# A change to a kernel

A Trainium2 kernel in Tile. Each change is traced through the code before it is run; then its result is given, and at the end why.

## The inputs

From the reference program:

~~~python
D_MODEL = 1024
BATCH = 1
SEQ = 512
DEPTH = 2
CHUNK = 64
LEFT_CHUNKS = 8
BAND = (LEFT_CHUNKS + 1) * CHUNK
HEAD_DIM = 64
N_HEADS_A = 8
N_HEADS_C = 8
WIDTH_A = N_HEADS_A * HEAD_DIM
WIDTH_C = N_HEADS_C * HEAD_DIM
POOL_WINDOWS = (2, 4, 8, 16)
N_POOL_GROUPS = 4
POOL_GROUP_DIM = 128
WIDTH_B = N_POOL_GROUPS * POOL_GROUP_DIM
REL_CLIP = 128
N_REL = 2 * REL_CLIP + 1
N_BRANCHES = 3
D_FF = 2816
Q_BLOCK = 128
N_MOD = 9
EPS = 1e-6
NEG_INF = -1e30
SPLIT_SIZES = (WIDTH_A, WIDTH_A, WIDTH_A, WIDTH_B, WIDTH_C, WIDTH_C, WIDTH_C, N_HEADS_C, N_BRANCHES * D_MODEL)
D_IN = sum(SPLIT_SIZES)
SPLIT_POINTS = tuple(int(p) for p in np.cumsum(SPLIT_SIZES)[:-1])
kernel_name = "hybrid_chunk_causal_encoder"
_drawn_inputs = setup_inputs
def setup_inputs(seed: int = 0) -> dict:
    key = jax.random.key(seed)
    ks = jax.random.split(key, 18)
    nrm = lambda k, shape, s: jax.random.normal(k, shape, jnp.float32) * s
    return {
        "x": nrm(ks[0], (BATCH, SEQ, D_MODEL), 1.0),
        "c": nrm(ks[1], (BATCH, D_MODEL), 1.0),
        "w_ada": nrm(ks[2], (DEPTH, D_MODEL, N_MOD * D_MODEL), 0.5 * D_MODEL ** -0.5),
        "b_ada": nrm(ks[3], (DEPTH, N_MOD * D_MODEL), 0.02),
        "norm_gain": 1.0 + nrm(ks[4], (DEPTH, 3, D_MODEL), 0.05),
        "ffn_w_gate": nrm(ks[5], (DEPTH, 2, D_MODEL, D_FF), D_MODEL ** -0.5),
        "ffn_w_up": nrm(ks[6], (DEPTH, 2, D_MODEL, D_FF), D_MODEL ** -0.5),
        "ffn_w_down": nrm(ks[7], (DEPTH, 2, D_FF, D_MODEL), D_FF ** -0.5),
        "w_in": nrm(ks[8], (DEPTH, D_MODEL, D_IN), D_MODEL ** -0.5),
        "qk_gain": 1.0 + nrm(ks[9], (DEPTH, 4, HEAD_DIM), 0.05),
        "rel_bias": nrm(ks[10], (DEPTH, N_HEADS_A, N_REL), 0.5),
        "forget_bias": 1.0 + 3.0 * jax.random.uniform(ks[11], (DEPTH, N_HEADS_C), jnp.float32),
        "w_pool": nrm(ks[12], (DEPTH, N_POOL_GROUPS, POOL_GROUP_DIM, POOL_GROUP_DIM), POOL_GROUP_DIM ** -0.5),
        "pool_scale": 1.0 + nrm(ks[13], (DEPTH, WIDTH_B), 0.05),
        "w_branch": nrm(ks[14], (DEPTH, N_BRANCHES, WIDTH_A, D_MODEL), WIDTH_A ** -0.5),
        "w_out": nrm(ks[15], (DEPTH, D_MODEL, D_MODEL), D_MODEL ** -0.5),
    }
def setup_inputs(seed=0):
    import zlib
    import numpy as np
    out = dict(_drawn_inputs(seed))
    spreads = {}
    factors = {'norm_gain': 2.765, 'qk_gain': 8.0, 'rel_bias': 4.331, 'pool_scale': 5.154}
    for name, (base, spread) in spreads.items():
        noise = np.random.default_rng([zlib.crc32(name.encode()), seed]).standard_normal(out[name].shape)
        drawn = base * np.exp(spread * noise) if base else spread * noise
        out[name] = __import__('jax').numpy.asarray(drawn.astype(out[name].dtype))
    for name, factor in factors.items():
        out[name] = (out[name] * factor).astype(out[name].dtype)
    return out
~~~

## The kernel

This version passes the check below. Parts that the changes do not touch are left out, as marked.

~~~python
import contextlib
import numpy as np
import concourse.bass as bass
import concourse.tile as tile
from concourse import mybir
from concourse.masks import make_identity
F32 = mybir.dt.float32
F32R = mybir.dt.float32r
I32 = mybir.dt.int32
AF = mybir.ActivationFunctionType
ALU = mybir.AluOpType
AX = mybir.AxisListType
P = 128
T = 512
D = 1024
KD = D // P
FF = 2816
KF = FF // P
L = 2
H = 8
HD = 64
NT = T // P
EPS = 1e-6
NEG = -1e30
BIG = 3.0e38
WINDOWS = (2, 4, 8, 16)
FVOFF = (0, 128, 384, 768)
FVLEN = 1280
def encoder_kernel(tc, xT, c, w_ada, b_ada, gains, w_gate, w_up, w_down, w_qkv, w_f, w_ubg,
# ... lines 30 to 32 left out
    def open_pool(**kw):
        p = tc.tile_pool(**kw)
        pools.append(p)
        return p.__enter__()
# ... lines 37 to 39 left out
    dr = open_pool(name="dr", bufs=1, space=bass.MemoryType.DRAM)
    mm = nc.tensor.matmul
    uid = [0]
    NB, NRAW = 17, 2
    def nm(s):
        uid[0] += 1
        return f"{s}_{uid[0]}"
    def st(shape, dt, tag, bufs):
        return sb.tile(shape, dt, tag=tag, bufs=bufs, name=nm(tag))
    def acc(shape=(P, T)):
        return ps.tile(list(shape), F32, tag="acc", bufs=4, name=nm("acc"))
    def mmt(shape=(P, T)):
        return ps.tile(list(shape), F32, tag="mm", bufs=4, name=nm("mm"))
    def blk(tag, dt=F32R):
        bufs = {"xv": 4, "v2": 4, "b": NB}[tag]
        return st([P, 2, T], dt, tag, bufs)
    def t1(cols=T):
        return st([P, cols], F32, "t1", 2)
    def t2(cols=T):
        return st([P, cols], F32, "t2", 3)
# ... lines 60 to 62 left out
    class Task:
        def __init__(self, due, fn, group=None):
            self.due, self.fn, self.group = due, fn, group
        def run(self):
            fn, self.fn = self.fn, None
            if fn is not None:
                fn()
    def later(delay, fn, group=None):
        t = Task(pe[0] + delay, fn, group)
        tasks.append(t)
        return t
    def poll(everything=False, group=None):
        if polling[0]:
            return
        polling[0] = True
        while True:
            ready = [t for t in tasks if t.fn is None or everything or t.due <= pe[0]
                     or (group is not None and t.group == group)]
            if not ready:
                break
            t = min(ready, key=lambda z: z.due)
            tasks.remove(t)
            t.run()
        polling[0] = False
    def triple(o, lh, ll, rh, rl, start, stop):
        poll()
        mm(o, lh, rh, start=start, stop=False)
        mm(o, lh, rl, start=False, stop=False)
        mm(o, ll, rh, start=False, stop=stop)
        pe[0] += 3.0 * max(o.shape[-1], 256) / T
    def add_product(o, lefts, rights, start):
        for k, ((lh, ll), (rh, rl)) in enumerate(zip(lefts, rights)):
            poll()
            mm(o, lh, rh, start=start and k == 0, stop=False, skip_group_check=True)
            mm(o, lh, rl, start=False, stop=False, skip_group_check=True)
            mm(o, ll, rh, start=False, stop=k == 3, skip_group_check=True)
            pe[0] += 3.0 * HALF / T
    ident = cp.tile([P, P], F32, name="ident")
    make_identity(nc, ident)
    ones = cp.tile([P, P], F32, name="ones")
    nc.vector.memset(ones, 1.0)
    silc = [st([P, D], F32, "b", NB)]
    sil_dram = dr.tile([1, D], F32, name="sil_dram")
    crow = st([1, D], F32, "b", NB)
    nc.scalar.dma_start(crow, c)
    nc.scalar.activation(crow, crow, AF.Silu)
    x_blocks, squares, crows = [], [], []
    for b in range(4):
        xb = blk("xv", F32)
        nc.sync.dma_start(xb, xT[:, 2 * b:2 * b + 2, :])
        x_blocks.append(xb)
        sq = st([P, 2, T], F32, "wlo" if b else "whi", 3)
        for a in range(2):
            nc.scalar.activation(sq[:, a, :], xb[:, a, :], AF.Square)
        squares.append(sq)
        if b < 2:
            pc = mmt()
            mm(pc, ones[0:1, :], crow[:, b * T:(b + 1) * T], start=True, stop=True)
            crows.append(pc)
    for b, pc in enumerate(crows):
        nc.scalar.copy(silc[0][:, b * T:(b + 1) * T], pc)
    badac = cp.tile([P, L, 9, KD], F32, name="badac")
    nc.sync.dma_start(badac, b_ada)
    gainc = cp.tile([P, L, 3, KD], F32, name="gainc")
    nc.sync.dma_start(gainc, gains)
    qkgc = cp.tile([P, L, 4], F32, name="qkgc")
    psc = cp.tile([P, L, 4], F32, name="psc")
    fbc = cp.tile([H, L], F32, name="fbc")
    icnt = cp.tile([P, 4, 16], F32, name="icnt")
    cmask = cp.tile([P, P], F32, name="cmask")
    nc.gpsimd.memset(cmask, 0.0)
    nc.gpsimd.affine_select(cmask, cmask, pattern=[[-1, P]], base=0, channel_multiplier=1,
                            compare_op=ALU.is_ge, fill=NEG)
    qg8 = cp.tile([P, L, 4], F32, name="qg8")
    def late_inputs():
        for tile_, src in ((qkgc, qk_gain), (psc, pool_scale), (fbc, fbias), (icnt, inv_cnt)):
            nc.sync.dma_start(tile_, src)
        nc.sync.dma_start(sil_dram, crow)
        nc.vector.tensor_scalar(qg8, qkgc, HD ** -0.5, None, op0=ALU.mult)
    hhi = cp.tile([P, KD, T], F32R, name="hhi")
    hlo = cp.tile([P, KD, T], F32R, name="hlo")
    x_dram = dr.tile([4, P, 2 * T], F32, name="x_dram")
    fv_dram = [dr.tile([H, FVLEN], F32, name=f"fv_dram{l}") for l in range(L)]
    th_dram = [dr.tile([3, 4, P, 2 * T], F32, name=f"th_dram{l}") for l in range(L)]
    u_dram = [dr.tile([4, P, T], F32, name=f"u_dram{l}") for l in range(L)]
    last = {}
    @contextlib.contextmanager
    def after(what):
        if what in last:
            with tc.issue_after(last[what]):
                yield
        else:
            yield
    modc = cp.tile([P, L, 9, KD], F32, name="modc")
    apre = cp.tile([P, L, 3, KD], F32, name="apre")
    def mod_step(l, j, d, tag="raw"):
        raw = st([P, D], F32, tag, {"v2": 4, "raw": NRAW, "b": NB}[tag])
        with after("dma"):
            nc.sync.dma_start(raw, w_ada[l, j, d])
        m = modc[:, l, j, d:d + 1]
        with after("norm"):
            dot = nc.vector.tensor_tensor_reduce(out=raw, in0=raw, in1=silc[0], scale=1.0,
                                                 scalar=badac[:, l, j, d:d + 1], op0=ALU.mult, op1=ALU.add,
# ... lines 166 to 180 left out
    def mod_pop():
        if mod_ptr[0] < len(mod_queue):
            mod_step(*mod_queue[mod_ptr[0]], mod_tag[0])
            mod_ptr[0] += 1
    def mod_need(l, j):
        while mod_ptr[0] < min(len(mod_queue), (l * 9 + j + 1) * 8 - 16):
            mod_pop()
    MOD_RATE = [1.0]
# ... lines 189 to 192 left out
    def behind(engine):
        if engine in gate:
            with tc.issue_after(gate[engine]):
                yield
        else:
            yield
    def side_work(side=True):
        if quiet[0] > 0:
            quiet[0] -= 1
            if quiet[0] == 0:
                gate.clear()
        elif side and in_ffn[0] and mod_tag[0] != "raw":
            mod_credit[0] += MOD_RATE[0]
            while mod_credit[0] >= 1.0:
                mod_credit[0] -= 1.0
                mod_pop()
    def wchunk(src, shape, side=True, spare=None, lo_eng=None, keep=False):
        lo_eng = lo_eng or nc.vector
        side_work(side)
        raw = st([P] + list(shape), F32, *(("b", NB) if spare else ("raw", NRAW)))
        last["dma"] = nc.sync.dma_start(raw, src).ins
        if spare == "ptb":
            both = st([P, 2] + list(shape), F32R, "ptb", 2)
            hi, lo = both[:, 0], both[:, 1]
        elif spare == "b":
            hi = st([P] + list(shape), F32R, "b", NB)
            lo = st([P] + list(shape), F32R, "b", NB)
        else:
            hi = st([P] + list(shape), F32R, "whi", 3)
            lo = st([P] + list(shape), F32R, "wlo", 3)
        with behind("scalar"):
            nc.scalar.copy(hi, raw)
        with behind("vector"):
            lo_eng.tensor_tensor(lo, raw, hi.bitcast(F32), op=ALU.subtract)
# ... lines 227 to 241 left out
    def rsqrt(v, n):
        return list(rsqrt_steps(v, n))[-1]
    def xd(d):
        return x_blocks[d // 2][:, d % 2, :]
    HALF = T // 2
    class Norm:
        def __init__(self, l, s, xtag):
            self.l, self.s, self.xtag = l, s, xtag
            self.ssum = st([P, T], F32, "ssum", 1)
            self.xa = [None] * 4
            self.work = [None, None]
            self.state = [0, 0]
            self.pieces = [[], []]
# ... lines 255 to 285 left out
        def back(self, hs, bank):
            self.back_start(hs, bank)
            while self.pieces[hs]:
                self.pieces[hs].pop(0)()
# ... lines 290 to 298 left out
            def piece(d):
                b = modc[:, self.l, 3 * self.s, d:d + 1]
                t = self.xa[d // 2][:, d % 2, cols]
                nc.vector.tensor_tensor(t, rb, t, op=ALU.mult)
                hi = hhi[:, d, cols]
                a_ins = nc.scalar.activation(hi, t, AF.Identity, bias=b)
                v_ins = nc.vector.scalar_tensor_tensor(hlo[:, d, cols], t, b, hi.bitcast(F32),
                                                       op0=ALU.add, op1=ALU.subtract)
                gate["scalar"], gate["vector"] = a_ins.ins, v_ins.ins
                last["norm"] = v_ins.ins
# ... lines 309 to 311 left out
    def split_to(hi, lo, src):
        nc.scalar.copy(hi, src)
        nc.vector.tensor_tensor(lo, src, hi.bitcast(F32), op=ALU.subtract)
# ... lines 315 to 321 left out
        def go(part, j, chunks):
            _, cols, accs = part
            for c, hi, lo in chunks:
                for kk in range(2):
                    a, b, x, y = lhs_rhs(hi[:, kk, :], lo[:, kk, :], 2 * c + kk, j)
                    triple(accs[j], a, b, x[:, cols], y[:, cols], start=(c == 0 and kk == 0),
                           stop=(c == nch - 1 and kk == 1))
# ... lines 329 to 350 left out
    def residual_tail(d, hs, acc_j, gate, nxt):
        cols = slice(0, T) if hs is None else slice(hs * HALF, (hs + 1) * HALF)
        x = xd(d)[:, cols]
        nc.vector.scalar_tensor_tensor(x, acc_j, gate, x, op0=ALU.mult, op1=ALU.add)
        if nxt is not None:
            nxt.norm.sq(d, hs)
            if d == KD - 1 and hs == 0:
                later(FRONT, lambda: nxt.norm.front(0, mmt))
                later(BACK, lambda: nxt.norm.back_start(0, mmt))
    FRONT, BACK, FRONT1, BACK1 = 8, 24, 16, 28
    FRONT2, BACK2 = 16, 28
    STEP = 3
    T_FIRST, T_STEP = 40, 16
    FIRST, SECOND = slice(0, HALF), slice(HALF, T)
    def minus(o, a, b):
        nc.vector.tensor_tensor(o, a, b, op=ALU.subtract)
    class Blocks:
        def __init__(self, xa=None, bias=None):
            self.xa, self.bias = xa, bias
            self.full, self.parts = [None] * 4, [None] * 4
            one = ((self.h, 0), (self.h, 2), (self.t1_t3, 0), (self.split, 0))
            two = ((self.t2_t4, 0), (self.split, 2))
            self.todo = [lambda fn=fn, i=i + m: fn(i) for steps in (one, two) for m in range(2) for fn, i in steps]
        def schedule(self, start, step):
            count = len(self.todo)
            for i in range(count):
                later(start + step * i, lambda i=i: self.todo.pop(0)() if len(self.todo) == count - i else None)
        def finish(self):
            while self.todo:
                self.todo.pop(0)()
        def h(self, q):
            if self.xa is None:
                self.full[q] = blk("v2", F32)
                k = slice(2 * q, 2 * q + 2)
                nc.vector.tensor_tensor(self.full[q], hhi[:, k, :].bitcast(F32), hlo[:, k, :].bitcast(F32), op=ALU.add)
            else:
                self.full[q] = self.xa[q]
                for a in range(2):
                    t = self.full[q][:, a, :]
                    nc.scalar.activation(t, t, AF.Identity, bias=self.bias[:, 2 * q + a:2 * q + a + 1])
        def t1_t3(self, m):
            b1, b2 = self.full[m], self.full[m + 2]
            minus(b1[:, :, FIRST], b1[:, :, SECOND], b1[:, :, FIRST])
            minus(b1[:, :, SECOND], b2[:, :, SECOND], b1[:, :, SECOND])
        def t2_t4(self, m):
            b1, b2 = self.full[m], self.full[m + 2]
            minus(b2[:, :, SECOND], b2[:, :, SECOND], b1[:, :, FIRST])
            minus(b2[:, :, FIRST], b2[:, :, FIRST], b2[:, :, SECOND])
        def split(self, q):
            self.parts[q] = blk("b"), blk("b")
            split_to(*self.parts[q], self.full[q])
        def operand(self, name):
            if name[0] == "B":
                k0 = 4 * (int(name[1]) - 1)
                cols = (FIRST, SECOND)[int(name[2]) - 1]
                return [(hhi[:, k0 + k, cols], hlo[:, k0 + k, cols]) for k in range(4)]
            q0, cols = {"T1": (0, FIRST), "T3": (0, SECOND), "T4": (2, FIRST), "T2": (2, SECOND)}[name]
            return [tuple(part[:, k % 2, cols] for part in self.parts[q0 + k // 2]) for k in range(4)]
    def seven(srcs, blocks, bank):
# ... lines 410 to 445 left out
        go(x, "S3", "T3", False)
        nc.scalar.copy(c[:, 3], x)
        go(w, "S4", "B22", False)
        tens(c[:, 1], w, c[:, 1], ALU.add)
# ... lines 450 to 452 left out
    def apply(parts, func, **kw):
        o = t1(T)
        n = T // len(parts)
        for i, p in enumerate(parts):
            nc.scalar.activation(o[:, i * n:(i + 1) * n], p, func, **kw)
        return o
    class Ffn:
        def __init__(self, l, s):
            self.l, self.s, self.ms = l, s, 2 * s
            self.norm = None
        def gate_up(self, which, n, **kw):
            return wchunk((w_gate, w_up)[which][self.l, self.s, n], (KD, P), **kw)
        def prefetch(self, xtag):
            mod_need(self.l, 3 * self.ms + 1)
            self.norm = Norm(self.l, self.ms, xtag)
        def prefetch_weights(self):
            self.pre = [self.gate_up(0, 0, spare="ptb"), self.gate_up(1, 0, spare="ptb"), self.gate_up(0, 1, spare="b")]
        def unit(self, o, w, cols=slice(0, T), ks=range(KD)):
            for k in ks:
                triple(o[:, cols], w[0][:, k, :], w[1][:, k, :], hhi[:, k, cols], hlo[:, k, cols],
                       k == 0, k == KD - 1)
        def act(self, n, pg, pu, sg=None):
            if sg is None:
                sg = apply([pg], AF.Silu)
            pr = t2(T)
            parts = pu if isinstance(pu, list) else [pu]
            m = T // len(parts)
            for i, p in enumerate(parts):
                cols = slice(i * m, (i + 1) * m)
                nc.vector.tensor_tensor(pr[:, cols], p, sg[:, cols], op=ALU.mult)
            a = blk("b")
            split_to(a[:, 0, :], a[:, 1, :], pr)
            return a
        def run(self, nxt):
# ... lines 487 to 490 left out
            for part, (f0, nf) in enumerate(parts):
                acts = []
                n = 0
                if part == 0 and self.norm is None:
                    acts = self.start()
                    n = 3
                    blocks = Blocks()
                elif part == 0:
                    g0, u0, g1 = self.pre
                    pg, pu, pg1 = mmt(), mmt(), mmt()
                    for hs in range(2):
                        self.norm.back(hs, acc if hs else mmt)
                        cols = slice(hs * HALF, (hs + 1) * HALF)
                        if hs == 0:
                            later(FRONT1, lambda: self.norm.front(1, acc))
                            later(BACK1, lambda: self.norm.back(1, acc))
                        for k in range(KD):
                            self.unit(pg, g0, cols, (k,))
                            self.unit(pu, u0, cols, (k,))
                        self.unit(pg1, g1, cols)
                    u1 = self.gate_up(1, 1)
                    acts.append(self.act(0, pg, pu))
                    pu1 = mmt()
                    self.unit(pu1, u1)
                    acts.append(self.act(1, pg1, pu1))
                    n = 2
                    blocks = Blocks(self.norm.xa, modc[:, l, 3 * ms])
                if part == 0:
                    blocks.schedule(T_FIRST, T_STEP)
                elif part == 1:
                    blocks.finish()
                MOD_RATE[0] = 0.0 if part else 1.0
                while part and n < nf:
                    both = [apply(p, AF.Silu)
                            for p in seven([w_gate[l, s, f0 + n + i] for i in range(2)], blocks, acc)]
                    ups = seven([w_up[l, s, f0 + n + i] for i in range(2)], blocks, mmt)
                    for i, sg in enumerate(both):
                        acts.append(self.act(n + i, None, ups[i], sg))
                    n += 2
                while n < nf:
                    g = self.gate_up(0, f0 + n)
                    u = self.gate_up(1, f0 + n)
                    pg, pu = mmt(), mmt()
                    self.unit(pg, g)
                    self.unit(pu, u)
                    acts.append(self.act(n, pg, pu))
                    n += 1
                mod_need(l, 3 * ms + 2)
                MOD_RATE[0] = 1.9 if l == 0 and s == 0 else 1.2
                for c0 in (0, T):
                    def src(c):
                        r0 = (f0 + 2 * c) * P
                        return w_down[l, s, r0:r0 + 2 * P, c0:c0 + T].rearrange("(k p) c -> p k c", p=P)
                    def ops(hi, lo, kt, j):
                        return (hi[:, j * P:(j + 1) * P], lo[:, j * P:(j + 1) * P],
                                acts[kt][:, 0, :], acts[kt][:, 1, :])
                    last = part == len(parts) - 1
                    if last and c0 == 0 and nxt is not None:
                        nxt.prefetch("v2")
                        mod_tag[0] = "raw"
                    split = last and c0 > 0
                    hook = None
                    if split:
                        hook = nxt.prefetch_weights if nxt is not None else (lambda: None)
                    for j, hs, o in k_outer(src, nf // 2, ops, hook):
                        d = c0 // P + j
                        residual_tail(d, hs, o, modc[:, l, 3 * ms + 2, d:d + 1], nxt if last else None)
                        if last and nxt is None:
                            cols = slice(0, T) if hs is None else slice(hs * HALF, (hs + 1) * HALF)
                            nc.sync.dma_start(out[:, d, cols], xd(d)[:, cols])
        def start(self):
            l = self.l
# ... lines 563 to 567 left out
            gate["vector"] = fold.ins
            pv = mmt((P, NT))
            for t in range(NT):
                mm(pv[:, t:t + 1], ssum[:, t * P:(t + 1) * P], ones[:, 0:1], start=True, stop=True)
# ... lines 572 to 577 left out
            for t in range(NT):
                if t % 2:
                    nc.scalar.activation(dg[:, t, :], ident, AF.Copy, scale=r[:, t:t + 1])
                else:
                    gate["vector"] = nc.vector.tensor_scalar(dg[:, t, :], ident, r[:, t:t + 1], None, op0=ALU.mult).ins
            rb = mmt()
            mm(rb, ones, dg.rearrange("p a b -> p (a b)"), start=True, stop=True)
            pgs = [(acc(), acc()), (acc(), acc()), (mmt(), mmt())]
            with behind("vector"):
                ready = [mod_step(l, 1, 0, "v2")]
            gate.clear()
            def h(d):
                t = t1(T)
                scaled = nc.vector.tensor_tensor(t, rb, xd(d), op=ALU.mult).ins
                a, b = apre[:, l, 0, d:d + 1], modc[:, l, 0, d:d + 1]
                nc.scalar.activation(hhi[:, d, :], t, AF.Identity, scale=a, bias=b)
                tb = mmt()
                nc.scalar.activation(tb, t, AF.Identity, scale=a, bias=b)
                nc.vector.tensor_tensor(hlo[:, d, :], tb, hhi[:, d, :].bitcast(F32), op=ALU.subtract)
# ... lines 597 to 601 left out
            def product(d, w):
                for n in range(3):
                    for which in range(2):
                        i = 3 * which + n
                        triple(pgs[n][which], w[0][:, i, :], w[1][:, i, :], hhi[:, d, :], hlo[:, d, :],
                               d == 0, d == KD - 1)
            for d in range(KD):
                w = wchunk(w_first[d], (6, P), side=False, lo_eng=nc.gpsimd)
                h(d)
                product(d, w)
# ... lines 612 to 615 left out
    def qkv_chunk(l, col, c, **kw):
        return wchunk(w_qkv[l, 2 * c * P:(2 * c + 2) * P, col * T:(col + 1) * T]
                      .rearrange("(k p) c -> p k c", p=P), (2, T), **kw)
    def proj(l, col, evac):
        accs = [acc() for _ in range(NT)]
        def three(t, k, hi, lo):
            tk = slice(t * P, (t + 1) * P)
            triple(accs[t], hhi[:, k, tk], hlo[:, k, tk], hi, lo, k == 0, k == KD - 1)
# ... lines 624 to 637 left out
        def __init__(self, tag, res):
            self.tag, self.res, self.sums = tag, res, None
            res.extend([None] * NT)
        def sum_tile(self):
            if self.sums is None:
                self.sums = st([P, NT, T], F32, "ptb", 2)
            return self.sums
        def done(self, t):
            b = st([P, H, 2, HD], F32R, self.tag, 4)
            a3 = self.sums[:, t, :].rearrange("p (h d) -> p h d", h=H)
            for odd in range(2):
                split_to(b[:, odd::2, odd, :], b[:, odd::2, 1 - odd, :], a3[:, odd::2, :])
            self.res[t] = b
        def begin(self):
            pass
    class Keys:
        def __init__(self, gcol, is_q, res):
            self.gcol, self.is_q, self.res = gcol, is_q, res
            self.lows = []
            self.sums = None
        def sum_tile(self):
            if self.sums is None:
                self.sums = st([P, NT, T], F32, "ptb", 2)
                self.ss = st([P, NT, H], F32, "qss", 2)
            return self.sums
        def done(self, t, a=None):
            a = self.sums[:, t, :] if a is None else a
            sq = t2(T)
            nc.scalar.activation(sq, a, AF.Square)
            nc.vector.tensor_reduce(self.ss[:, t, :], sq.rearrange("p (h d) -> p h d", h=H), axis=AX.X, op=ALU.add)
        def evac(self, t, a):
            nc.scalar.copy(self.sum_tile()[:, t, :], a)
            self.done(t, a)
# ... lines 671 to 673 left out
            def first():
                v = st([P, NT * H], F32, "nt_v32", 2)
                nc.vector.tensor_scalar(v, ss.rearrange("p t h -> p (t h)"), 1.0 / HD, EPS,
                                        op0=ALU.mult, op1=ALU.add)
                norm_of["steps"] = rsqrt_steps(v, NT * H)
                next(norm_of["steps"])
            def step():
                norm_of["r"] = next(norm_of["steps"])
            def scale(t):
                q3 = qn[:, t, :].rearrange("p (h d) -> p h d", h=H)
                r = norm_of["r"][:, t * H:(t + 1) * H].unsqueeze(2).to_broadcast([P, H, HD])
                nc.vector.tensor_tensor(q3, q3, r, op=ALU.mult)
# ... lines 686 to 712 left out
            def ready(p):
                if len(todo) >= 4 - p:
                    if heads[0] < (Q_GATE if is_q else K_GATE)[p]:
                        later(8, lambda: ready(p))
                    else:
                        while len(todo) >= 4 - p:
                            todo.pop(0)()
            for p in range(4):
                later(TURN + 12 * p, lambda p=p: ready(p))
    def proj_qk(l, col, keys):
        yield from proj(l, col, keys.evac)
        keys.begin()
    def split_chunk(raw):
        hi, lo = st([P, 2, T], F32R, "whi", 3), st([P, 2, T], F32R, "wlo", 3)
        with behind("scalar"):
            nc.scalar.copy(hi, raw)
        with behind("vector"):
            nc.vector.tensor_tensor(lo, raw, hi.bitcast(F32), op=ALU.subtract)
        return hi, lo
    def qkv_raw(l, col, kh, c, tag):
        side_work()
        raw = st([P, 2, T], F32, tag, {"b": NB, "raw": NRAW}[tag])
        r0 = (4 * kh + 2 * c) * P
        src = w_qkv[l, r0:r0 + 2 * P, col * T:(col + 1) * T].rearrange("(k p) c -> p k c", p=P)
        last["dma"] = nc.sync.dma_start(raw, src).ins
        return raw
# ... lines 739 to 743 left out
        def bank(name):
            if name not in banks:
                banks[name] = [(mmt if name == "y" else acc)() for _ in two]
            return banks[name]
# ... lines 748 to 765 left out
        def copy_out(name, out, t0, done=False):
            for t in two:
                nc.scalar.copy(out.sum_tile()[:, t0 + t, :], banks[name][t])
                if done:
                    out.done(t0 + t)
        def add_out(name, out, t0):
            for t in two:
                s = out.sum_tile()[:, t0 + t, :]
                nc.vector.tensor_tensor(s, banks[name][t], s, op=ALU.add)
                out.done(t0 + t)
        def p1():
            if pre is None:
                kept["a11"] = [qkv_raw(l, cols[0], 0, c, "b") for c in two]
                product("x", lambda c: split_chunk(kept["a11"][c]), "B11", True)
            else:
                kept["a11"] = [p[2] for p in pre[:2]]
                product("x", lambda c: pre[c][:2], "B11", True)
            copy_out("x", first, 0)
        def p2():
            def left(c):
                if pre is not None:
                    return kept["a12"][c]
                raw = qkv_raw(l, cols[0], 1, c, "raw")
                parts = split_chunk(raw)
                if "s2" in kept:
                    minus(kept["s2"][c], raw, kept["s2"][c])
                    kept["s4"] = kept["s2"]
                return parts
            product("y", left, "B21", True)
            add_out("y", first, 0)
        def left5(c):
                if "ready" in kept and c == 0:
                    return kept["ready"]
                a21 = qkv_raw(l, cols[1], 0, c, "b")
                a22 = qkv_raw(l, cols[1], 1, c, "raw")
                s1 = st([P, 2, T], F32, "b", NB)
                nc.vector.tensor_tensor(s1, a21, a22, op=ALU.add)
                kept["a21"].append(a21)
                kept["s1"].append(s1)
                return split_chunk(s1)
        def prep5():
            kept["ready"] = left5(0)
        def p5():
            product("w", left5, "T1", True)
            copy_out("w", second, 2)
        def p6():
            kept["s2"] = kept["s1"]
            def left(c):
                minus(kept["s2"][c], kept["s1"][c], kept["a11"][c])
                return split_chunk(kept["s2"][c])
            product("x", left, "T2", False)
            copy_out("x", first, 2)
        def p7():
            def left(c):
                minus(kept["a11"][c], kept["a11"][c], kept["a21"][c])
                return split_chunk(kept["a11"][c])
            product("x", left, "T3", False)
            add_out("x", second, 2)
        def p3():
            def left(c):
                if "s4" in kept:
                    return split_chunk(kept["s4"][c])
                raw = qkv_raw(l, cols[0], 1, c, "raw")
                minus(kept["s2"][c], raw, kept["s2"][c])
                return split_chunk(kept["s2"][c])
            product("w", left, "B22", False)
            add_out("w", first, 2)
        def p4():
            product("x", lambda c: split_chunk(qkv_raw(l, cols[1], 1, c, "raw")), "T4", False)
            copy_out("x", second, 0, True)
# ... lines 836 to 847 left out
    TURN = 52
    PACE = 5
    Q_GATE, K_GATE = (2, 2, 4, 4), (6, 6, 8, 8)
    def finish_turns(upto=3):
        for todo in turns:
            while len(todo) >= 4 - upto:
                todo.pop(0)()
    def forget(l):
        raw = st([P, KD, H], F32, "wf", 1)
        nc.sync.dma_start(raw, w_f[l])
        f2 = st([P, KD, 40], F32R, "ssum", 1)
        nc.gpsimd.memset(f2.bitcast(F32), 0.0)
        split_to(f2[:, :, :H], f2[:, :, 32:32 + H], raw)
        pf = mmt()
        for k in range(KD):
            poll()
            mm(pf[:40, :], f2[:, k, :], hhi[:, k, :], start=(k == 0), stop=False)
            mm(pf[:40, :], f2[:, k, :], hlo[:, k, :], start=False, stop=(k == KD - 1))
            pe[0] += 2.0
        z = t1(T)[:H, :]
        nc.scalar.copy(z, pf[32:32 + H, :])
        nc.vector.scalar_tensor_tensor(z, pf[:H, :], fbc[:, l:l + 1], z, op0=ALU.add, op1=ALU.add)
        a = t2(T)[:H, :]
        nc.vector.scalar_tensor_tensor(a, z, -1.0, z, op0=ALU.mult, op1=ALU.min)
        nc.scalar.activation(a, a, AF.Exp)
        nc.vector.tensor_scalar(a, a, 1.0, None, op0=ALU.add)
        nc.scalar.activation(a, a, AF.Ln)
        nc.vector.scalar_tensor_tensor(z, z, 0.0, a, op0=ALU.min, op1=ALU.subtract)
        cum = t2(T)[:H, :]
        nc.vector.tensor_tensor_scan(cum, z, z, 0.0, op0=ALU.add, op1=ALU.bypass)
        fv = st([H, 768], F32, "strip", 2)
        fz = st([H, T], F32, "ssum", 1)
        for i in range(NT):
            n = (i + 1) * P
            o = fv[:, FVOFF[i]:FVOFF[i] + n] if i < 3 else fz
            nc.vector.tensor_scalar(o, cum[:, :n], -1.0, cum[:, i * P:i * P + 1], op0=ALU.mult, op1=ALU.add)
        nc.sync.dma_start(fv_dram[l][:, :768], fv)
        nc.sync.dma_start(fv_dram[l][:, 768:], fz)
        yield
    def strip_a(l, h):
        s = st([P, 768], F32, "strip", 2)
        nc.sync.dma_start(s[:, :T], rel[l, h])
        nc.gpsimd.memset(s[0:64, T - 64:T], NEG)
        return [s[:, T - (i + 1) * P:T] for i in range(NT)]
    def strip_c(l, h):
        s = st([P, 768], F32, "strip", 2)
        nc.sync.dma_start(s, fv_dram[l][h:h + 1, :768].broadcast_to([P, 768]))
        z = st([P, T], F32, "ssum", 1)
        nc.sync.dma_start(z, fv_dram[l][h:h + 1, 768:].broadcast_to([P, T]))
        r = [s[:, FVOFF[i]:FVOFF[i] + (i + 1) * P] for i in range(3)] + [z]
        for i in range(NT):
            dg = r[i][:, i * P:(i + 1) * P]
            nc.gpsimd.tensor_tensor(dg, dg, cmask, op=ALU.add)
        return r
    def attention(qs, ks, vs, strip, ys, filler, budget, group, hooks={}):
        open_pt = {}
        def logits(h, i, strips):
# ... lines 905 to 907 left out
            n = (i + 1) * P
            s = mmt()
            mm(s[:, :n], q[:, odd, i * P:(i + 1) * P], k[:, odd, :n], start=True, stop=False)
            mm(s[:, :n], ql[:, odd, i * P:(i + 1) * P], k[:, odd, :n], start=False, stop=True)
            lg = t1(T)[:, :n]
            mx = st([P, 1], F32, "mx", 4)
            nc.vector.tensor_tensor_reduce(out=lg, in0=s[:, :n], in1=strips[i], scale=-1.0, scalar=BIG,
# ... lines 915 to 919 left out
            nc.vector.reciprocal(rs, sm)
            eng = nc.vector if i == NT - 1 else nc.gpsimd
            eng.tensor_scalar(pr, pr, rs, None, op0=ALU.mult)
            pe[0] += 0.5 * (i + 1.5)
            later(LAG_T, lambda: turn(h, i, pr), group)
        def turn(h, i, pr):
            half, c = divmod(i, 2)
# ... lines 927 to 929 left out
            pt = open_pt[h]
            tp = mmt()
            for j in range(i + 1):
                nc.tensor.transpose(tp[:, j * P:(j + 1) * P], pr[:, j * P:(j + 1) * P], ident)
            tv = tp[:, :(i + 1) * P].rearrange("p (j q) -> p j q", q=P)
            dh = pt[:, 0, :i + 1, c * P:(c + 1) * P]
            dl = pt[:, 1, :i + 1, c * P:(c + 1) * P]
            nc.scalar.copy(dh, tv)
            nc.vector.tensor_tensor(dl, tv, dh.bitcast(F32), op=ALU.subtract)
            pe[0] += 0.55 * (i + 1)
            if c == 1:
                later(LAG_V, lambda: weigh(h, half, pt), group)
        def weigh(h, half, pt):
            p, off = divmod(h, 2)
            rows = slice(off * HD, off * HD + HD)
            other = slice(HD - off * HD, 2 * HD - off * HD)
            if off == 0 and half == 0:
                ys.append(blk("b"))
            y = ys[p]
            o = mmt((P, HALF))
            nj = 2 * half + 2
            for j in range(nj):
# ... lines 952 to 955 left out
            cols = slice(half * HALF, (half + 1) * HALF)
            yl = t1(T)[:, :HALF]
            nc.scalar.copy(yl[rows, :], o[other, :])
            nc.vector.tensor_tensor(yl[rows, :], o[rows, :], yl[rows, :], op=ALU.add)
            nc.scalar.copy(y[rows, 0, cols], yl[rows, :])
            nc.gpsimd.tensor_tensor(y[rows, 1, cols], yl[rows, :], y[rows, 0, cols].bitcast(F32), op=ALU.subtract)
            pe[0] += 1.0 * nj
        for h in range(H):
# ... lines 964 to 968 left out
            for i in range(NT):
# ... lines 970 to 973 left out
                goal = pe[0] + budget
                while filler is not None and pe[0] < goal:
                    if next(filler, "end") == "end":
                        filler = None
                poll()
        if filler is not None:
            for _ in filler:
                pass
    LAG_T, LAG_V = 30, 14
    def inputs(l, i, bank, w=None):
        hi, lo = w or wchunk(w_ubg[l, i], (KD, P))
        o = bank()
        for k in range(KD):
            triple(o, hi[:, k, :], lo[:, k, :], hhi[:, k, :], hlo[:, k, :], k == 0, k == KD - 1)
            yield
        return o
    def pool_in(l, g, bank, w=None):
        pu = yield from inputs(l, g, bank, w)
        u = t1(T)
        nc.scalar.copy(u, pu)
        nc.sync.dma_start(u_dram[l][g], u)
    def gate_in(l, n, d, bank, dest=None):
        pg = yield from inputs(l, 4 + n * KD + d, bank)
        th = t1(T) if dest is None else dest
        nc.scalar.activation(th, pg, AF.Tanh, scale=0.5)
        if dest is None:
            nc.sync.dma_start(th_dram[l][n, d // 2, :, (d % 2) * T:(d % 2 + 1) * T], th)
    def gate_pair(l, n, q, tag):
        g = blk(tag, F32)
        nc.sync.dma_start(g, th_dram[l][n, q].rearrange("p (a t) -> p a t", a=2))
        return g
    def pool_front(l, g):
        w = WINDOWS[g]
        u = st([P, T + 16], F32, "b", NB)
        nc.gpsimd.memset(u[:, :16], 0.0)
        nc.sync.dma_start(u[:, 16:], u_dram[l][g])
        cur = u
        step = 1
        while step < w:
            nx = st([P, T + 16], F32, "strip", 2)
            nc.gpsimd.memset(nx[:, :16], 0.0)
            nc.vector.tensor_tensor(nx[:, 16:], cur[:, 16:], cur[:, 16 - step:T + 16 - step], op=ALU.add)
            cur = nx
            step *= 2
        hd = st([P, 16], F32, "hd", 1)
        nc.vector.tensor_tensor(hd, cur[:, 16:32], icnt[:, g, :], op=ALU.mult)
        df = st([P, T], F32, "ssum", 1)
        nc.vector.scalar_tensor_tensor(df[:, 16:], cur[:, 32:], 1.0 / w, u[:, 32:], op0=ALU.mult, op1=ALU.subtract)
        nc.vector.tensor_tensor(df[:, :16], hd, u[:, 16:32], op=ALU.subtract)
        b = blk("b")
        split_to(b[:, 0, :], b[:, 1, :], df)
        return b
    def pool_back(l, g, b, wp, ys):
        py = acc()
        triple(py, wp[0][:, g, :], wp[1][:, g, :], b[:, 0, :], b[:, 1, :], True, True)
        y = blk("b")
        sc = psc[:, l, g:g + 1]
        nc.scalar.activation(y[:, 0, :], py, AF.Identity, scale=sc)
        nc.vector.scalar_tensor_tensor(y[:, 1, :], py, sc, y[:, 0, :].bitcast(F32), op0=ALU.mult, op1=ALU.subtract)
        ys.append(y)
    def wpool_load(l):
        raw = st([P, 4, P], F32, "t1", 2)
        nc.sync.dma_start(raw, w_pool[l].rearrange("g c e -> c g e"))
        w = st([P, 2, 4, P], F32R, "pta", 1)
        split_to(w[:, 0], w[:, 1], raw)
        return w[:, 0], w[:, 1]
    def merge_units(l, n, ys, put, gates):
        wb = None
        for d in range(KD):
            if d % 2 == 0:
                wb = wchunk(w_branch[l, n, d:d + 2].rearrange("a p k c -> p a k c"), (2, 4, P))
            th = yield from gates(d)
            bh, bl = wb
            pb = acc()
            if n == 0 and d == 0:
                poll(group="a")
            for k in range(4):
                triple(pb, bh[:, d % 2, k, :], bl[:, d % 2, k, :], ys[k][:, 0, :], ys[k][:, 1, :], k == 0, k == 3)
                yield
            put(d, pb, th)
    def drain(*gens):
        for it in gens:
            for _ in it:
                pass
    class Mixer:
        def __init__(self, l):
            self.l = l
        def prefetch(self, xtag):
            mod_need(self.l, 5)
            self.norm = Norm(self.l, 1, xtag)
        def prefetch_weights(self):
            self.pre = [qkv_chunk(self.l, 2, c, spare=t, keep=True) for c, t in enumerate(("ptb", "ptb", "b"))]
        def run(self, nxt):
            l = self.l
            in_ffn[0] = False
            for b in range(4):
                nc.gpsimd.dma_start(x_dram[b], x_blocks[b].rearrange("p a t -> p (a t)"))
            g = qkgc[:, l, :]
            g8 = qg8[:, l, :]
            qa, ka, va, qc, kc, vc = [], [], [], [], [], []
            ya, yb, yc = [], [], []
            blocks = Blocks(self.norm.xa, modc[:, l, 3])
            first_in = []
            def ahead(_):
                first_in.append(wchunk(w_ubg[l, 0], (KD, P)))
            def second_half(prep):
                self.norm.back(1, mmt)
                blocks.schedule(4, 4)
                drain(pool_in(l, 0, mmt, first_in[0]), pool_in(l, 1, mmt))
                prep()
                drain(pool_in(l, 2, mmt))
                blocks.finish()
            ga = [lambda _, d=d: drain(gate_in(l, 0, d, mmt)) for d in range(4)]
            self.norm.back(0, mmt)
            later(FRONT2, lambda: self.norm.front(1, mmt))
            later(BACK2, lambda: self.norm.back(1, mmt))
            wide(l, (2, 5), (Values("xv", va), Values("v2", vc)), blocks,
                 (ahead, "P1", "P2", second_half, "P5", "P6", ga[0], "P3", "P7", lambda _: drain(forget(l)), "P4"), self.pre)
            wide(l, (0, 1), (Keys(g8[:, 0:1], True, qa), Keys(g[:, 1:2], False, ka)), blocks,
                 ("P1", "P5", ga[1], "P6", "P2", ga[2], "P7", "P3", "P4"))
            drain(pool_in(l, 3, mmt))
            ga[3](None)
            finish_turns()
            turns.clear()
            heads[0] = 0
            def fill_a():
                yield from proj_qk(l, 3, Keys(g8[:, 2:3], True, qc))
                yield from proj_qk(l, 4, Keys(g[:, 3:4], False, kc))
                for d in range(4, KD):
                    yield from gate_in(l, 0, d, acc)
            attention(qa, ka, va, lambda h: strip_a(l, h), ya, fill_a(), FILL_A, "a")
            heads[0] = H
            m = []
            def put_a(d, pb, th):
                nc.vector.scalar_tensor_tensor(th, th, 1.0, pb, op0=ALU.add, op1=ALU.mult)
            def put_c(d, pb, th):
                md = m[d // 2][:, d % 2, :]
                tmp = t2(T)
                nc.vector.scalar_tensor_tensor(tmp, th, 1.0, pb, op0=ALU.add, op1=ALU.mult)
                nc.gpsimd.tensor_tensor(md, md, tmp, op=ALU.add)
            mh = []
            def put_b(d, pb, th):
                put_c(d, pb, th)
                b = blk("v2" if d < 4 else "b")
                split_to(b[:, 0, :], b[:, 1, :], m[d // 2][:, d % 2, :])
                mh.append(b)
            ubs = {}
            def gates_a(d):
                yield
                return m[d // 2][:, d % 2, :]
            def gates_c(d):
                if d % 2 == 0:
                    gc.append(gate_pair(l, 2, d // 2, "b"))
                yield
                return gc[d // 2][:, d % 2, :]
            def gates_b(d):
                if d % 2 == 0 and len(gb) <= d // 2:
                    gb.append(blk("b", F32))
                th = gb[d // 2][:, d % 2, :]
                if d >= 4:
                    yield from gate_in(l, 1, d, acc, th)
                return th
            gb, gc = [], []
            def fill_c():
                m.extend(gate_pair(l, 0, q, "xv") for q in range(4))
                for d in range(3):
                    yield from gate_in(l, 2, d, acc)
                yield from merge_units(l, 0, ya, put_a, gates_a)
                for d in range(3, KD):
                    yield from gate_in(l, 2, d, acc)
            pooled = []
            def start_dots():
                silc[0] = st([P, D], F32, "b", NB)
                nc.sync.dma_start(silc[0], sil_dram.broadcast_to([P, D]))
                in_ffn[0], mod_tag[0], MOD_RATE[0] = True, "b", 1.0
            def pool_two():
                pooled.extend(pool_front(l, gi) for gi in (len(pooled), len(pooled) + 1))
            attention(qc, kc, vc, lambda h: strip_c(l, h), yc, fill_c(), FILL_C, "c",
                      {4: start_dots})
            finish_turns()
            turns.clear()
            wp = wpool_load(l)
            pool_two()
            for d in range(4):
                if d % 2 == 0:
                    gb.append(blk("b", F32))
                drain(gate_in(l, 1, d, acc, gb[d // 2][:, d % 2, :]))
            poll(True)
            pool_two()
            mc = merge_units(l, 2, yc, put_c, gates_c)
            for gi in range(4):
                later(2 if gi < 2 else 40 + 8 * gi, lambda gi=gi: pool_back(l, gi, pooled[gi], wp, yb))
            drain(mc)
            poll(True)
            mb = merge_units(l, 1, yb, put_b, gates_b)
            drain(mb)
            in_ffn[0], mod_tag[0] = False, "raw"
            for b in range(4):
                xb = blk("xv", F32)
                nc.sync.dma_start(xb, x_dram[b].rearrange("p (a t) -> p a t", a=2))
                x_blocks[b] = xb
            mod_need(l, 5)
            for c0 in (0, T):
                def src(c):
                    return w_out[l, 2 * c * P:(2 * c + 2) * P, c0:c0 + T].rearrange("(k p) c -> p k c", p=P)
                def ops(hi, lo, kt, j):
                    return (hi[:, j * P:(j + 1) * P], lo[:, j * P:(j + 1) * P], mh[kt][:, 0, :], mh[kt][:, 1, :])
                if c0 == 0:
                    nxt.prefetch("b")
                for j, hs, o in k_outer(src, 4, ops, nxt.prefetch_weights if c0 else None):
                    d = c0 // P + j
                    residual_tail(d, hs, o, modc[:, l, 5, d:d + 1], nxt)
    FILL_A, FILL_C = 9.0, 9.0
# ... lines 1187 to 1189 left out
    for i, ph in enumerate(phases):
        ph.run(phases[i + 1] if i + 1 < len(phases) else None)
    poll(True)
    for p in reversed(pools):
        p.__exit__(None, None, None)
_NAMES = ["xT", "c", "w_ada", "b_ada", "gains", "w_gate", "w_up", "w_down", "w_qkv", "w_f", "w_ubg",
          "qk_gain", "rel", "fbias", "w_pool", "pool_scale", "w_branch", "w_out", "inv_cnt", "w_first"]
def _layout(i):
# ... lines 1198 to 1203 left out
    r["gains"] = a["norm_gain"].reshape(L, 3, KD, P).transpose(3, 0, 1, 2)
    tiles = lambda w: w.reshape(w.shape[:-2] + (KD, P, w.shape[-1] // P, P))
    r["w_gate"] = tiles(a["ffn_w_gate"]).transpose(0, 1, 4, 3, 2, 5)
    r["w_up"] = tiles(a["ffn_w_up"]).transpose(0, 1, 4, 3, 2, 5)
# ... lines 1208 to 1226 left out
def kernel(**inputs):
    import concourse.bacc as _bacc
    import concourse.tile as _tile
    from concourse import mybir as _mybir
    from concourse.bass_utils import run_bass_kernel_spmd as _run
    nc = _bacc.Bacc("TRN2", target_bir_lowering=False, num_devices=1)
    arrays, args = {}, []
    for name, a in zip(_NAMES, _layout(inputs)):
        arrays[f"in_{name}_dram"] = a
        args.append(nc.dram_tensor(f"in_{name}_dram", a.shape, _mybir.dt.from_np(a.dtype), kind="ExternalInput").ap())
    args.append(nc.dram_tensor("out_0_dram", (P, KD, T), _mybir.dt.from_np(np.dtype("float32")),
# ... lines 1238 to 1244 left out
~~~

## The check

Each version is built for the chip and then run in the instruction-level simulator with its race detector on. The run must end, and the outputs must be finite and agree with the reference within bounds. A version can fail by a data race, a semaphore race, a deadlock, NaN or inf, wrong values, a read of memory that it has not written, or a refusal by the build. The simulator fills memory that was never written with NaN and refuses most reads of bytes that still belong to an earlier tile. Tile gives a tile its slot at its first write; tiles of one tag take their slots in the order in which the code first writes them, while other ready work may be reordered; a deadlock over slots is found when the kernel is built.

## Change 1, to the kernel above

~~~diff
--- before.py
+++ after.py
@@ -144,7 +144,7 @@
     x_dram = dr.tile([4, P, 2 * T], F32, name="x_dram")
     fv_dram = [dr.tile([H, FVLEN], F32, name=f"fv_dram{l}") for l in range(L)]
     th_dram = [dr.tile([3, 4, P, 2 * T], F32, name=f"th_dram{l}") for l in range(L)]
-    u_dram = [dr.tile([4, P, T], F32, name=f"u_dram{l}") for l in range(L)]
+    u_dram = [dr.tile([4, P, 2, T], F32R, name=f"u_dram{l}") for l in range(L)]
     last = {}
     @contextlib.contextmanager
     def after(what):
@@ -989,9 +989,10 @@
         return o
     def pool_in(l, g, bank, w=None):
         pu = yield from inputs(l, g, bank, w)
-        u = t1(T)
-        nc.scalar.copy(u, pu)
-        nc.sync.dma_start(u_dram[l][g], u)
+        u = st([P, T + 16], F32, "b", NB)
+        nc.gpsimd.memset(u[:, :16], 0.0)
+        nc.scalar.copy(u[:, 16:], pu)
+        later(14 + 4 * g, lambda: pool_front(l, g, u))
     def gate_in(l, n, d, bank, dest=None):
         pg = yield from inputs(l, 4 + n * KD + d, bank)
         th = t1(T) if dest is None else dest
@@ -1002,11 +1003,8 @@
         g = blk(tag, F32)
         nc.sync.dma_start(g, th_dram[l][n, q].rearrange("p (a t) -> p a t", a=2))
         return g
-    def pool_front(l, g):
+    def pool_front(l, g, u):
         w = WINDOWS[g]
-        u = st([P, T + 16], F32, "b", NB)
-        nc.gpsimd.memset(u[:, :16], 0.0)
-        nc.sync.dma_start(u[:, 16:], u_dram[l][g])
         cur = u
         step = 1
         while step < w:
@@ -1022,7 +1020,7 @@
         nc.vector.tensor_tensor(df[:, :16], hd, u[:, 16:32], op=ALU.subtract)
         b = blk("b")
         split_to(b[:, 0, :], b[:, 1, :], df)
-        return b
+        nc.sync.dma_start(u_dram[l][g], b)
     def pool_back(l, g, b, wp, ys):
         py = acc()
         triple(py, wp[0][:, g, :], wp[1][:, g, :], b[:, 0, :], b[:, 1, :], True, True)
@@ -1079,9 +1077,9 @@
             def second_half(prep):
                 self.norm.back(1, mmt)
                 blocks.schedule(4, 4)
-                drain(pool_in(l, 0, mmt, first_in[0]), pool_in(l, 1, mmt))
+                drain(pool_in(l, 0, mmt, first_in[0]), pool_in(l, 1, mmt), pool_in(l, 2, mmt))
                 prep()
-                drain(pool_in(l, 2, mmt))
+                drain(pool_in(l, 3, mmt))
                 blocks.finish()
             ga = [lambda _, d=d: drain(gate_in(l, 0, d, mmt)) for d in range(4)]
             self.norm.back(0, mmt)
@@ -1090,8 +1088,8 @@
             wide(l, (2, 5), (Values("xv", va), Values("v2", vc)), blocks,
                  (ahead, "P1", "P2", second_half, "P5", "P6", ga[0], "P3", "P7", lambda _: drain(forget(l)), "P4"), self.pre)
             wide(l, (0, 1), (Keys(g8[:, 0:1], True, qa), Keys(g[:, 1:2], False, ka)), blocks,
-                 ("P1", "P5", ga[1], "P6", "P2", ga[2], "P7", "P3", "P4"))
-            drain(pool_in(l, 3, mmt))
+                 ("P1", "P5", ga[1], "P6", "P2", "P7", "P3", "P4"))
+            ga[2](None)
             ga[3](None)
             finish_turns()
             turns.clear()
@@ -1146,23 +1144,22 @@
                 silc[0] = st([P, D], F32, "b", NB)
                 nc.sync.dma_start(silc[0], sil_dram.broadcast_to([P, D]))
                 in_ffn[0], mod_tag[0], MOD_RATE[0] = True, "b", 1.0
-            def pool_two():
-                pooled.extend(pool_front(l, gi) for gi in (len(pooled), len(pooled) + 1))
             attention(qc, kc, vc, lambda h: strip_c(l, h), yc, fill_c(), FILL_C, "c",
                       {4: start_dots})
             finish_turns()
             turns.clear()
             wp = wpool_load(l)
-            pool_two()
+            for gi in range(4):
+                pooled.append(blk("b"))
+                nc.sync.dma_start(pooled[gi], u_dram[l][gi])
             for d in range(4):
                 if d % 2 == 0:
                     gb.append(blk("b", F32))
                 drain(gate_in(l, 1, d, acc, gb[d // 2][:, d % 2, :]))
             poll(True)
-            pool_two()
             mc = merge_units(l, 2, yc, put_c, gates_c)
             for gi in range(4):
-                later(2 if gi < 2 else 40 + 8 * gi, lambda gi=gi: pool_back(l, gi, pooled[gi], wp, yb))
+                later(2 + 10 * gi, lambda gi=gi: pool_back(l, gi, pooled[gi], wp, yb))
             drain(mc)
             poll(True)
             mb = merge_units(l, 1, yb, put_b, gates_b)
~~~

### Trace

**Step 1. The hunks.**
- `u_dram` becomes `[4, P, 2, T]` F32R and now holds split pairs.
- `pool_in`: `u` moves from tag "t1" to a `[P, T+16]` tile of tag "b". It gains a GpSimd memset, loses its DMA, and schedules `pool_front` through `later(14 + 4*g)`.
- `pool_front` takes `u`, uses tags "strip" (2 slots), "hd" (1), "ssum" (1) and "b", and ends with a DMA of `b` to `u_dram[l][g]`.
- `second_half` now runs all four `pool_in` calls.
- `ga[2]` leaves the second `wide` and runs after it.
- `pool_two` is replaced by four loads into `blk("b")`.
- The `pool_back` delays become 2, 12, 22, 32.

**Step 2. Operand legality.**
- `nc.gpsimd.memset(u[:, :16], 0.0)` targets SBUF, which GpSimd may write.
- `nc.scalar.copy(u[:, 16:], pu)` reads fp32 PSUM on ScalarE and writes SBUF at byte 64, which is element-aligned.
- `u` needs 528 × 4 = 2112 bytes, under the 4096 of a `blk("b")` slot, so no tag grows.
- The two new DMA forms, `nc.sync.dma_start(u_dram[l][g], b)` and `nc.sync.dma_start(pooled[gi], u_dram[l][gi])`, have shape `[P, 2, T]` on both sides and both have a float32r destination.
- The Trainium skill ("DMA: Bandwidth & Descriptors") states that a float32r source is read as float32, so a float32r destination always casts. It also states that a cast is possible only from the GpSimd queue and that this is enforced at build time.
- Both DMAs are issued on `nc.sync`, the hardware descriptor path. Every printed DMA of the old code has an F32 destination, among them `raw`, `gate_pair` with `blk(tag, F32)`, and `xb = blk("xv", F32)`.
- Does a line close this? No `bitcast(F32)` stands on either operand: `b = blk("b")` and `pooled.append(blk("b"))` both take the default `dt=F32R`.
- By the stated rule the store in `pool_front` counts as a casting DMA on the Sync queue. It is first traced in layer 0, in the first `wide`. That leads to a refusal at build.

**Step 3. When the `pool_front` tasks fire.** `inputs` does 8 triples of width 512, so each call adds 24 to `pe`. Let A be `pe` at the start of the first `pool_in`.
- g=0 ends at A+24 and is due at A+38, inside `pool_in` 1.
- g=1 ends at A+48 and is due at A+66, inside `pool_in` 2.
- g=2 ends at A+72 and is due at A+94, inside `pool_in` 3.
- g=3 ends at A+96 and is due at A+122, after `pool_in` 3.

`product` and `wide` are partly left out, but every `triple` polls and adds to `pe`. P5, P6 and `ga[0]` (24) stand before `forget`. All four stores are therefore traced long before the loads, and `u_dram[l][gi]` is written in full before it is read.

**Step 4. The single "ssum" slot.** `df` now falls between `Norm.ssum` and `forget`'s `f2`. Can `df` wait on a `Norm.ssum` reader that comes later? `second_half` opens with `self.norm.back(1, mmt)`, which empties `pieces[1]`. `front` and `back_start` are left out. On the printed lines the norm work is emitted before the first `df`.
- Each `df` is written and read inside one call of `pool_front`, so the slot passes df0, df1, df2, df3, then `f2`, then `fz`.
- `poll` is guarded by `polling[0]`, so no task starts inside another.
- A `df` traced while `f2` is live would matter, because `forget` polls between its matmuls. The last task is due at A+122, and `forget` starts after P5, P6, `ga[0]`, P3 and P7, beyond A+96+24 plus those products. The task has fired by then.

**Step 5. The "strip" slots.** For g=3 the window is 16 and `step` takes 1, 2, 4, 8, giving four `nx` tiles over 2 slots.
- nx0 reads `u`, nx1 reads nx0, and nx2 takes nx0's slot after nx1 is written.
- nx3 takes nx1's slot.
- `forget`'s `fv` comes later, and no attention strip is live yet.

The chain has no cycle. Columns read are `16 - step` to `T + 16 - step`. The lowest is 8, which the memset of `[:, :16]` covers in both `u` and `nx`.

**Step 6. Pressure on tag "b", 17 slots, in the first `wide`.** Live tiles at about A+122:
- `kept["a11"]`: 2.
- The third prefetch: raw, hi and lo, up to 3.
- `blocks.parts`: 8 once `finish()` has run.
- `a21` and `s1`: up to 4.
- `u3` and its `b`: 2.

That sum is 19 if every tile overlaps. The third prefetch is `kept["a12"]`-like data read in P2, before `second_half`. Its set-up is left out, as is whether its raw tile outlives P2. Without those three the count is 16, which fits. A slot deadlock is possible here but does not follow from printed lines.

**Step 7. Tag "b" at the tail.** Four `pooled` tiles now load at once, where the old code held two before `gb` and four after the second `pool_two`. The live set is `yc` 4, `silc` 1, `pooled` 4, `gb` 2, `gc` 1 to 2, `yb` up to 4, and a `mod_step` raw tile. Each `pool_back` writes one `y` and frees one `pooled` tile, so the two together stay near 5. The total is about 15, within 17. The earlier `pool_back` times take `acc` banks. `merge_units` holds one `pb` at a time, and each `py` is complete within its task, so 4 slots suffice.

**Step 8. Completeness of moved work.** `ga[0]` to `ga[3]` each still run once, before `gate_pair(l, 0, q, "xv")` loads `th_dram`. The `pool_back` tasks fire in order 0 to 3, so `yb[k]` matches group k. `poll(True)` precedes `merge_units(l, 1, yb, ...)`. `icnt` comes from `late_inputs`, whose call is left out. `forget` reads `fbc` from that same call in the same `wide`, and the mixer follows a whole FFN phase. The removed DMA round trip carried only tile dependencies, and these now run directly from the ScalarE copy to the VectorE add through `u`.

**Step 9. Weighing.** Values, write-before-read order and the small tags close. The "b" count of step 6 is tight, and a build-time deadlock is possible but unproven. The finding of step 2 does not depend on schedule: two new Sync-queue DMAs have float32r destinations, which the skill page counts as casts reserved for GpSimd. It is met while tracing, ahead of slot scheduling. The forecast is a refusal by the build at `nc.sync.dma_start(u_dram[l][g], b)`, with a slot deadlock ranked second.

Verdict before the run: the build refuses it (chance of passing: 17 in 100).

### Result

The version was refused by the build.

~~~text
ValueError: only gpsimd can initiate dmas that cast (dtypes that differ, or float32r to float32r), but attempted to cast in_=AP(tensor=Tile(name='b_619_4045', shape=VecI64([128, 2, 512]), dtype=dt.float32r, base_partition=0, manual_sbuf_range=None, manual_base_name=None, donated_from=None), offset=0, ap=[[1024, 128], [512, 2], [1, 512]], const_val=None, runtime_checks=(), dep_tracking_offset=None) to out=AP(tensor=Tile(name='u_dram0_125', shape=VecI64([4, 128, 2, 512]), dtype=dt.float32r, base_partition=0, manual_sbuf_range=None, manual_base_name=None, donated_from=None), offset=0, ap=[[1024, 128], [512, 2], [1, 512]], const_val=None, runtime_checks=(), dep_tracking_offset=None)
  line 85, in poll: t.run()
  line 69, in run: fn()
  line 995, in <lambda>: later(14 + 4 * g, lambda: pool_front(l, g, u))
  line 1023, in pool_front: nc.sync.dma_start(u_dram[l][g], b)
~~~

## Trying a fix

Step 2 found it: the message's `in_` is the float32r split pair `b`, its `out` the float32r `u_dram0`, and the refused line is the `nc.sync` store in `pool_front`. The load into `pooled[gi]` has the same slip. Both must leave from GpSimd, which keeps F32R storage on both sides.

~~~diff
--- before.py
+++ after.py
@@ -1021,5 +1021,5 @@
         b = blk("b")
         split_to(b[:, 0, :], b[:, 1, :], df)
-        nc.sync.dma_start(u_dram[l][g], b)
+        nc.gpsimd.dma_start(u_dram[l][g], b)
     def pool_back(l, g, b, wp, ys):
         py = acc()
@@ -1152,5 +1152,5 @@
             for gi in range(4):
                 pooled.append(blk("b"))
-                nc.sync.dma_start(pooled[gi], u_dram[l][gi])
+                nc.gpsimd.dma_start(pooled[gi], u_dram[l][gi])
             for d in range(4):
                 if d % 2 == 0:
~~~

GpSimd may start float32r DMAs, so both refusals go. `split_to` wrote both halves as F32R, so a further rounding should change nothing, and the matmuls still read tiles written as F32R. The remaining risk is tag "b": about 16 tiles in the first `wide` (two `a11`, eight parts, two `a21`, two `s1`, `u` and its pair) and about 15 at the tail, against 17. A left-out line could add more, so a slot deadlock stays possible but less likely than a pass. Chance of passing: 76 in 100.

The patched version passed the check.

The run confirms that both float32r DMAs build from GpSimd and that tag "b" fits its 17 slots in this version; the patched version was not run on a chip. The patch cures the fault for the check and keeps the whole change except the Sync queue for these DMAs. "Both must leave from GpSimd" is too strong: float32 on both sides, as through `bitcast(F32)`, requests no cast. The two hunks passed together, so neither is proven alone.

## Why change 1 failed

A DMA with a float32r destination casts, even from a float32r source, and only GpSimd may start it. The build's message and the Trainium skill ("DMA: Bandwidth & Descriptors") both say so. Before the change the pooling round trip was plain float32: `u` came from `t1(T)`, and `u_dram` was F32 on both transfers.

On a chip. The build refuses this version, so no program exists and nothing reaches a chip.

The trace in hindsight. Step 2 decided it, with the right rule and line. The due times A+38, A+66 and A+94 hold as counted, and A+122 holds if `prep()` adds nothing to `pe`. Steps 3, 4 and 6 leaned on left-out lines, and step 6 guessed the third prefetch's role. The "b" slot deadlock that steps 6 and 9 left open does not occur in the patched version, which builds with the same tiles and the same `pool_front` delays.

To carry over. When a change adds a DMA or alters the dtype of a DMA operand, check the destination dtype against the issuing queue, including defaults such as `blk`'s `dt=F32R`: a float32r destination counts as a cast even from a float32r source, and only GpSimd may issue it, as with every DMA that casts.
